# A change to a kernel

A Trainium2 kernel in raw Bass. Each change is traced through the code before it is run; then its result is given, and at the end why.

## The inputs

From the reference program:

~~~python
D_MODEL = 1024
BATCH = 1
SEQ = 256
DEPTH = 2
DN_HEADS = 8
DN_DK = 128
DN_DV = 128
DN_CONV = 4
DN_CHUNK = 64
SB_HEADS = 8
SB_DH = 64
SB_BLOCK = 128
D_FF = 3584
N_EXPERTS = 8
TOP_K = 2
MOE_BLOCK = 128
EPS = 1e-6
N_DENSE = (DEPTH + 1) // 2
N_MOE = DEPTH // 2
N_BRANCH = 2
DN_QK = DN_HEADS * DN_DK
DN_V = DN_HEADS * DN_DV
SB_W = SB_HEADS * SB_DH
_WIDTHS = (2 * DN_QK + DN_V, DN_V, DN_HEADS, DN_HEADS, SB_W, SB_W, SB_W, N_BRANCH * D_MODEL)
IN_COLS = sum(_WIDTHS)
SPLIT_AT = tuple(int(s) for s in np.cumsum(_WIDTHS)[:-1])
DEPTH_2 = 1
N_MEM = 256
SSD_D_INNER = D_MODEL
SSD_HEAD_DIM = 64
SSD_HEADS = SSD_D_INNER // SSD_HEAD_DIM
SSD_GROUPS = 4
SSD_HEADS_PER_GROUP = SSD_HEADS // SSD_GROUPS
SSD_STATE = 128
SSD_CONV = 4
SSD_CHUNK = 128
SSD_CONV_DIM = SSD_D_INNER + 2 * SSD_GROUPS * SSD_STATE
DIL_PAIRS = ((128, 1), (512, 4), (2048, 16))
DIL_HEADS_PER_GROUP = 4
DIL_HEAD_DIM = 64
DIL_HEADS = len(DIL_PAIRS) * DIL_HEADS_PER_GROUP
MEM_HEADS = 4
OFF_Z = 0
def setup_inputs(seed=0):
    out = dict(first_inputs(seed))
    for name, value in second_inputs(seed + 1).items():
        if name != "x":
            out[name + "_2"] = value
    return out
def setup_inputs(seed=0):
    import zlib
    import numpy as np
    out = dict(_drawn_inputs(seed))
    spreads = {}
    factors = {'dn_out_norm': 2.702,
     'router_b': 3.534,
     'dil_q_norm_w_2': 5.625,
     'dil_k_norm_w_2': 4.982,
     'mem_norm_w_2': 5.187,
     'mem_q_norm_w_2': 7.384,
     'mem_k_norm_w_2': 6.007,
     'ssd_conv_b_2': 8.0,
     'ssd_d_2': 8.0,
     'ssd_norm_w_2': 5.355,
     'norm_ffn_w_2': 3.814}
    for name, (base, spread) in spreads.items():
        noise = np.random.default_rng([zlib.crc32(name.encode()), seed]).standard_normal(out[name].shape)
        drawn = base * np.exp(spread * noise) if base else spread * noise
        out[name] = __import__('jax').numpy.asarray(drawn.astype(out[name].dtype))
    for name, factor in factors.items():
        out[name] = (out[name] * factor).astype(out[name].dtype)
    return out
~~~

## The kernel

This version passes the check below. Parts that the changes do not touch are left out, as marked.

~~~python
from contextlib import ExitStack
import numpy as np
import concourse.bass as bass
from concourse import mybir
F32 = mybir.dt.float32
U32 = mybir.dt.uint32
I32 = mybir.dt.int32
F32R = mybir.dt.float32r
ALU = mybir.AluOpType
ACT = mybir.ActivationFunctionType
AX = mybir.AxisListType
P = 128
T = 256
TT = T // P
D = 1024
KC = D // P
EPS = 1e-6
NEG = -1.0e30
R = 3
# ... lines 20 to 25 left out
NE = 8
# ... lines 27 to 44 left out
NK = 128
# ... lines 46 to 105 left out
class Kern:
# ... lines 107 to 117 left out
        self.ps = ctx.enter_context(nc.psum_tensor("psum_all", [P, 8, 512], F32))
# ... lines 119 to 132 left out
    def issue(self, sp, upto):
        upto = min(upto, len(self.value))
        for name, g0, n, loads, each in self.groups:
            lo, hi = max(self.issued, g0), min(upto, g0 + n)
# ... lines 137 to 174 left out
    def signals(self, n):
        return [next(self.sems) for _ in range(n)]
# ... lines 177 to 193 left out
def half(ps, b):
    return ps[:, b // 2, (b % 2) * T:(b % 2) * T + T]
# ... lines 196 to 204 left out
        self.squared, self.summed, self.mean, self.root, self.inverse, self.normed, self.ready, self.made, self.split = signals
# ... lines 206 to 242 left out
def project(k, name, src, norm, parts, h, dest, ahead=R, conv=None, extra=None):
    H = 2
    HALF = SLOT // 2
    with ExitStack() as ctx:
# ... lines 247 to 253 left out
        with k.stage(name) as st:
            block = st.block
            nm.begin(st.signals(9), half(k.ps, 12))
            high_made, low_made, copied, scaled, step, convolved, done = st.signals(7)
# ... lines 258 to 278 left out
            def _(pe):
                nm.sums(pe)
                for i, (g, blk) in enumerate(panels):
                    if i >= R:
                        pe.wait_ge(copied, i - R + 1)
                    hi = high[:, i % H].rearrange("p (c n) -> p c n", c=KC)
                    lo = k.low[:, g % R].rearrange("p (c n) -> p c n", c=KC)
# ... lines 286 to 373 left out
def place_rows(ps, rows, p0=0):
# ... lines 375 to 386 left out
def prologue(k):
    a = k.a
    with ExitStack() as ctx:
# ... lines 390 to 392 left out
        with k.stage("prologue") as st:
            block = st.block
            in_tables, in_rows, in_x, rows_zero, turned, moved, exp_a = st.signals(7)
# ... lines 396 to 465 left out
class ModulationSums:
# ... lines 467 to 492 left out
    def units(self, dve, s):
        if s + 1 >= len(self.upto):
            return
        for u in range(self.upto[s], self.upto[s + 1]):
            dve.wait_ge(self.arrived[u % self.n_buf], 16 * (u // self.n_buf + 1))
            for e in range(2):
                self.chunk(dve, u // 4, 2 * (u % 4) + e, self.buf[:, u % self.n_buf, e])
# ... lines 500 to 550 left out
def rms(k, name, src, out, scale, shift=None, upto=0):
    with ExitStack() as ctx:
        sq = k.sb(f"sq_{name}", [P, KC, T], ctx=ctx)
        rs = k.sb(f"rs_{name}", [P, T], ctx=ctx)
        with k.stage(name) as st:
            block = st.block
            squared, summed, mean, root, chain, done = st.signals(6)
# ... lines 558 to 629 left out
def delta_heads(k, l, gcol, grow, bcol, brow):
    n, ia, w, rows = DNH, 2 * l, k.wba[:, l], 16
    x = k.proj[:, Q0:Q0 + 16]
    with ExitStack() as ctx:
# ... lines 634 to 640 left out
        with k.stage(f"delta_heads{l}") as st:
            block = st.block
            projected, biased, act_chain, logged, dve_chain, sums, turned, turned_out, spread, moved, has_beta, cleared = st.signals(12)
            squared, summed, mean, root, inverse, unit_spread, unit = st.signals(7)
# ... lines 645 to 735 left out
def delta_rule(k, l):
    H = DNH
    SYS = [(c, hh) for c in range(TT) for hh in (0, 4)]
    with ExitStack() as ctx:
# ... lines 740 to 754 left out
        with k.stage(f"delta_products{l}") as st:
            block = st.block
            turned, taken, multiplied, spread, decayed, chain, facs, facs_e, in_level, ends, parted = st.signals(11)
# ... lines 758 to 819 left out
        with k.stage(f"delta_inverse{l}") as st:
            block = st.block
            masked, right, copied, both, updated = st.signals(5)
# ... lines 823 to 953 left out
    with ExitStack() as ctx:
        sq = k.sb(f"sq_out{l}", [P, 8, T], ctx=ctx)
        rs = k.sb(f"rs_out{l}", [P, T], ctx=ctx)
        with k.stage(f"delta_norm{l}") as st:
            block = st.block
            squared, summed, mean, root, inverse, spreaded, weighed, done = st.signals(8)
# ... lines 960 to 994 left out
def to_tokens(k, name, blk0, n, out):
    with k.stage(name) as st:
        turned, moved = st.signals(2)
# ... lines 998 to 1012 left out
class StickBreaking:
    W = T + P
    H = SBH
# ... lines 1016 to 1115 left out
def branches(k, name, parts, gates, wout, gate, ahead=R, H=2):
# ... lines 1117 to 1121 left out
    with ExitStack() as ctx:
# ... lines 1123 to 1134 left out
        with k.stage(name) as st:
            block = st.block
            opened, made, taken, chain, source_made, source_split, high_made, low_made, merged_made, merged_split = st.signals(10)
# ... lines 1138 to 1316 left out
class DenseSwiglu:
# ... lines 1318 to 1323 left out
    def bound(self, pe, first):
        for b in range(4):
            mm = pe.matmul(self.k.ps[:, 4 + b, :], self.zero[:, 0:P], self.zero[:], start=first, stop=not first,
                           skip_group_check=True)
        return mm
    def products(self, pe, it):
# ... lines 1330 to 1343 left out
        for j in range(4):
            pe.wait_ge(self.hidden, it * 4 + (j + 2))
            for d in range(KC):
                mm = pe.matmul(self.acc[d], w2[:, j, d * P:(d + 1) * P], self.hid[:, j], start=False, stop=False,
                               skip_group_check=True)
# ... lines 1349 to 1377 left out
def ffn(k, norm, gate):
    F = FF // 512
    HALF = SLOT // 2
    with ExitStack() as ctx:
# ... lines 1382 to 1390 left out
        with k.stage("ffn") as st:
# ... lines 1392 to 1394 left out
            zeroed, high_made, low_made, silued, gated, hid_made, hid_split, out_done, added = st.signals(9)
# ... lines 1396 to 1423 left out
            def _(pe):
# ... lines 1425 to 1432 left out
                def up(u):
                    for h in range(2):
                        if u > 0:
                            pe.wait_ge(gated, 2 * (u - 1) + h + 1)
                        for q in range(2):
                            pe.wait_ge(low_made, count(q, h, u))
                            hi, lo = (t[:, q, h].rearrange("p (c n) -> p c n", c=KC) for t in (high, low))
# ... lines 1440 to 1447 left out
                def down(u):
                    for h in range(2):
                        pe.wait_ge(low_made, count(2, h, u))
                        pe.wait_ge(hid_split, 2 * u + h + 1)
                        hi, lo = (t[:, 2, h].rearrange("p (b n) -> p b n", b=2) for t in (high, low))
                        for j in range(2):
                            for d in range(KC):
                                for w, x in ((hi, hid_high), (hi, hid_low), (lo, hid_high)):
                                    mm = pe.matmul(acc[d], w[:, j, d * P:(d + 1) * P], x[:, u % 2, 2 * h + j], start=False, stop=False,
                                                   skip_group_check=True)
# ... lines 1458 to 1544 left out
def moe(k, gate, weight, gathered, scatter, largest):
    F = FF // 512
    rounds = NE * F
    with ExitStack() as ctx:
# ... lines 1549 to 1555 left out
        with k.stage("moe") as st:
            block = st.block
            zeroed, out_done, added, w1_used, w3_used, down_used, *dense = st.signals(10)
            silued, hidden, turned, turned_high, copied, out_moved, tokens_high, tokens_in = st.signals(8)
            high_made, low_made = st.signals(R), st.signals(R)
# ... lines 1561 to 1613 left out
            def _(pe):
# ... lines 1615 to 1620 left out
                with pe.If(tokens <= P):
                    def up(e, f):
# ... lines 1623 to 1625 left out
                        for q in range(2):
                            pe.wait_ge((silued, hidden)[q], it + 1)
                            hi = high[:, q].rearrange("p (c n) -> p c n", c=KC)
                            lo = k.low[:, q].rearrange("p (c n) -> p c n", c=KC)
                            for c in range(KC):
                                if c % 4 == 0:
                                    pe.wait_ge(low_made[q], it * 2 + (c // 4 + 1))
# ... lines 1633 to 1637 left out
                    def turn(e, f):
                        it = e * F + f
                        pe.wait_ge(hidden, it + 2)
                        pe.wait_ge(copied, it + 1)
# ... lines 1642 to 1644 left out
                    def down(e, f):
                        it = e * F + f
                        pe.wait_ge(copied, it + 2)
                        if f == 0:
                            pe.wait_ge(out_moved, e + 1)
                        hi = high[:, 2].rearrange("p (b n) -> p b n", b=4)
                        lo = k.low[:, 2].rearrange("p (b n) -> p b n", b=4)
                        for j in range(4):
                            if j % 2 == 0:
                                pe.wait_ge(low_made[2], it * 2 + (j // 2 + 1))
# ... lines 1655 to 1675 left out
            def _(act):
# ... lines 1677 to 1679 left out
                with act.If(tokens <= P):
                    act.sem_inc(silued, 1)
                    act.sem_inc(out_moved, 1)
                    def split(q, it):
                        for h in range(2):
                            act.wait_ge(k.moe_in[q][h], it * 16 + (16 * F + 16))
                            act.activation(high[:, q, h * HALF:(h + 1) * HALF], k.ring[:, q, h * HALF:(h + 1) * HALF],
                                           ACT.Copy).then_inc(high_made[q], 1)
# ... lines 1688 to 1718 left out
            def _(dve):
                tokens = dve.value_load(largest[0:1, 0:1], min_val=0, max_val=T)
                dve.sem_inc(down_used, 4)
                with dve.If(tokens > P):
                    dve.sem_inc(mlp.hidden, 1)
                    over(dve, lambda e, it: mlp.gates(dve, e, it))
                with dve.If(tokens <= P):
                    dve.sem_inc(hidden, 1)
                    dve.sem_inc(turned, 1)
                    dve.sem_inc(copied, 1)
                    def split(q, it):
                        for h in range(2):
                            part = slice(h * HALF, (h + 1) * HALF)
                            dve.wait_ge(high_made[q], it * 2 + (h + 1))
                            dve.tensor_tensor(k.low[:, q, part], k.ring[:, q, part], high[:, q, part].bitcast(F32),
                                              ALU.subtract).then_inc(low_made[q], 1)
# ... lines 1735 to 1739 left out
                    def turned_part(it):
                        dve.wait_ge(turned_high, it + 1)
                        dve.tensor_tensor(turned_l[:], k.ps[:, 2, :].rearrange("p (j t) -> p j t", j=4), turned_h[:].bitcast(F32),
                                          ALU.subtract).then_inc(copied, 1)
# ... lines 1744 to 1760 left out
def router(k, weight, gathered, scatter, largest):
    with ExitStack() as ctx:
# ... lines 1763 to 1769 left out
        chosen = k.sb("token_chosen", [P, TT, NE], ctx=ctx)
# ... lines 1771 to 1776 left out
        with k.stage("router") as st:
            block = st.block
            scored, chain, apart, exped, weighed, turned, turned_out, spread, moved = st.signals(9)
# ... lines 1780 to 1806 left out
            def _(dve):
# ... lines 1808 to 1814 left out
                dve.tensor_tensor(pr[:, :, 1], top[:, :, 1], top[:, :, 0], ALU.subtract).then_inc(apart, 1)
                dve.wait_ge(exped, 1)
# ... lines 1817 to 1822 left out
                dve.tensor_tensor(wt[:], wt[:], w2[:], ALU.add).then_inc(weighed, 1)
# ... lines 1824 to 1828 left out
            def _(act):
                act.wait_ge(apart, 1)
                act.activation(pr[:, :, 1], pr[:, :, 1], ACT.Exp).then_inc(exped, 1)
# ... lines 1832 to 1834 left out
                act.activation(weight[:], place_rows(k.ps, P)[:, 8:16], ACT.Copy).then_inc(moved, 1)
        with k.stage("dispatch") as st:
            block = st.block
            ranked, chain, selected, rows_turned, rows_moved, weights_turned, bank_free, filled, moved = st.signals(9)
# ... lines 1839 to 1842 left out
            def _(pe):
# ... lines 1844 to 1847 left out
                pe.matmul(k.ps[:, 0, 2 * NE:3 * NE], k.ones, chosen[:, 1], start=False, stop=True).then_inc(ranked, 1)
# ... lines 1849 to 1858 left out
                for c in range(KC):
# ... lines 1860 to 1862 left out
                    if c > 1:
                        pe.wait_ge(moved, c - 1)
# ... lines 1865 to 1871 left out
            def _(dve):
                link = Chain(dve, chain)
                dve.wait_ge(ranked, 1)
# ... lines 1875 to 1883 left out
            def _(act):
# ... lines 1885 to 1889 left out
                for c in range(KC):
                    b = 6 if c % 2 == 0 else 2
                    act.wait_ge(filled, c + 1)
                    act.activation(gathered[:, :, c * P:(c + 1) * P], k.ps[:, b:b + 2, :].rearrange("p b (e s) -> p (b e) s", e=4), ACT.Copy).then_inc(moved, 1)
def memory_keys(k, mk, mv):
    with ExitStack() as ctx:
        mt = k.sb("memT", [P, KC, T], ctx=ctx)
        with ExitStack() as c2:
            rows = k.sb("mem_rows", [P, TT, D], ctx=c2)
            with k.stage("memory_load") as st:
                block = st.block
                in_mem, turned, moved = st.signals(3)
# ... lines 1902 to 1915 left out
                def _(act):
                    act.wait_ge(turned, 1)
                    act.activation(mt[:], place_rows(k.ps, P)[:, 0:KC], ACT.Copy).then_inc(moved, 1)
# ... lines 1919 to 1921 left out
        with k.stage("memory_k_move") as st:
            moved, = st.signals(1)
# ... lines 1924 to 1927 left out
            def _(act):
                act.activation(mk[:], k.proj[:, 0:6], ACT.Copy).then_inc(moved, 1)
        to_tokens(k, "memory_turn", 6, 6, mv)
def memory_unit(k, name, b0, w):
# ... lines 1932 to 1939 left out
    with ExitStack() as ctx:
# ... lines 1941 to 1943 left out
        with k.stage(name) as st:
            block = st.block
            squared, summed, mean, root, inverse, spreaded, done, paired = st.signals(8)
# ... lines 1947 to 1957 left out
            def _(pe):
# ... lines 1959 to 1961 left out
                mm.then_inc(summed, 1)
                pe.wait_ge(paired, 1)
                pe.wait_ge(inverse, 1)
                for b in range(6):
                    pe.matmul(half(k.ps, 8 + b), spread(b), rs[0:MH], start=True, stop=True).then_inc(spreaded, 1)
            @block.vector
            def _(dve):
                dve.wait_ge(summed, 1)
                dve.tensor_scalar(rs[0:MH], k.ps[0:MH, 0, 0:T], 1.0 / MD, EPS, ALU.mult, ALU.add).then_inc(mean, 1)
                dve.wait_ge(root, 1)
                dve.reciprocal(rs[0:MH], rs[0:MH]).then_inc(inverse, 1)
                for b in range(6):
# ... lines 1974 to 1976 left out
                    dve.scalar_tensor_tensor(x, x, k.col(w, b % 3, 1), half(k.ps, 8 + b), ALU.mult, ALU.mult).then_inc(done, 1)
def ssd(k):
    W = T + P
    with ExitStack() as ctx:
# ... lines 1981 to 1986 left out
        with k.stage("ssd_products") as st:
            block = st.block
            turned, multiplied, moved = st.signals(3)
# ... lines 1990 to 2003 left out
            def _(dve):
                dve.wait_ge(turned, 1)
                for i in range(TT):
                    src = place_rows(k.ps, P)[:, 0:8, i * P:(i + 1) * P].rearrange("p b (h e) -> p b h e", h=2)
                    dt = dtcol[:, i].rearrange("p (b h) -> p b h", b=8).unsqueeze(3).to_broadcast([P, 8, 2, 64])
                    dve.tensor_tensor(xdt[:, i].rearrange("p (b h e) -> p b h e", b=8, h=2), src, dt, ALU.mult).then_inc(moved, 1)
            @block.scalar
            def _(act):
                act.wait_ge(multiplied, 1)
                act.activation(cb[:], k.ps[:, 4:8, 0:W], ACT.Copy).then_inc(moved, 1)
        dec = k.sb("ssd_decay", [P, 4, W], ctx=ctx)
        with k.stage("ssd_heads") as st:
            block = st.block
            spread, placed, exped, chain, weights, out_ready, out_taken, opened = st.signals(8)
            H = SSH
# ... lines 2019 to 2022 left out
            def _(pe):
# ... lines 2024 to 2027 left out
                def mix(h):
# ... lines 2029 to 2034 left out
                    pe.matmul(o[:, P:T], xdt[:, 1, 64 * h:64 * h + 64], dec[:, h % 4, T:W], start=False, stop=True, skip_group_check=True).then_inc(out_ready, 1)
# ... lines 2036 to 2041 left out
            def _(dve):
                def place(h):
# ... lines 2044 to 2048 left out
                    dve.scalar_tensor_tensor(d[:, 0:P], r[:, 0:P], a0, k.neg_le, ALU.subtract, ALU.add).then_inc(placed, 1)
                    dve.tensor_scalar(d[:, P:T], r[:, P:T], a0, None, ALU.subtract).then_inc(placed, 1)
                    dve.scalar_tensor_tensor(d[:, T:W], r[:, P:T], a1, k.neg_le, ALU.subtract, ALU.add).then_inc(placed, 1)
                def times(h):
                    dve.wait_ge(exped, h + 1)
                    dve.tensor_tensor(dec[:, h % 4], dec[:, h % 4], cb[:, h // 4], ALU.mult).then_inc(weights, 1)
                def take(b):
                    dve.wait_ge(out_ready, 2 * b + 2)
                    dve.scalar_tensor_tensor(k.o[:, b], k.proj[:, XS0 + b], k.col("ssd_d", b, 1), k.ps[:, 4 + b % 2, 0:T],
                                             ALU.mult, ALU.add).then_inc(out_taken, 1)
# ... lines 2059 to 2066 left out
            def _(act):
                for h in range(H):
                    act.wait_ge(placed, 3 * h + 3)
                    act.activation(dec[:, h % 4], dec[:, h % 4], ACT.Exp).then_inc(exped, 1)
# ... lines 2071 to 2079 left out
def second_norms(k, masks, parts):
# ... lines 2081 to 2090 left out
    with ExitStack() as ctx:
# ... lines 2092 to 2102 left out
        with k.stage("second_norms") as st:
            block = st.block
            in_pos, in_masks, pos_f, positions, chain, angled, sined = st.signals(7)
# ... lines 2106 to 2136 left out
            def _(pe):
# ... lines 2138 to 2168 left out
                for b in range(4):
                    spread_mem(b, half(k.ps, (14, 15, 0, 1)[b])).then_inc(mem_spread, 1)
# ... lines 2171 to 2173 left out
                for b in range(4, 6):
                    spread_mem(b, half(k.ps, 2 + b - 4)).then_inc(mem_spread, 1)
                for g in range(SSG):
                    pe.matmul(half(k.ps, 4 + g), k.ident[:, SSD + g:SSD + g + 1].to_broadcast([P, P]), rs[:], start=True, stop=True).then_inc(ssd_spread, 1)
            @block.vector
            def _(dve):
# ... lines 2180 to 2187 left out
                link(dve.tensor_scalar(turn[:], turn[:], ROUND, None, ALU.add))
                link(dve.tensor_scalar(turn[:], turn[:], ROUND, None, ALU.subtract))
                for c in (PI_1, PI_2, PI_3):
                    link(dve.scalar_tensor_tensor(ang[:], turn[:], -c, ang[:], ALU.mult, ALU.add))
                dve.wait_ge(cleared, 1)
                for r0, n, bank, summed, count in ((DIL, 24, 0, dil_summed, 64), (SSD, SSG, 1, ssd_summed, 2 * P), (MEM, MH, 2, mem_summed, MD)):
                    dve.wait_ge(summed, 1)
                    dve.tensor_scalar(rs[r0:r0 + n], k.ps[r0:r0 + n, bank, 0:T], 1.0 / count, EPS, ALU.mult, ALU.add).then_inc(mean, 1)
                link(dve.tensor_scalar(sn[:], ang[:], PI_MAX, -PI_MAX, ALU.min, ALU.max))
                link(dve.tensor_scalar(cs[:], ang[:], float(np.pi / 2), None, ALU.add))
# ... lines 2198 to 2214 left out
                for b in range(4):
                    dve.wait_ge(mem_spread, b // 2 * 2 + 2)
                    unit_mem(b, half(k.ps, (14, 15, 0, 1)[b]))
                dve.wait_ge(sined, 2)
                for m in range(2):
# ... lines 2220 to 2224 left out
                    link(dve.tensor_tensor(y, y, tmp[:], ALU.add))
                for b in range(4, 6):
                    dve.wait_ge(mem_spread, 6)
                    unit_mem(b, half(k.ps, 2 + b - 4))
                dve.wait_ge(gated, 2)
                for b in range(8):
                    if b % 4 == 0:
                        dve.wait_ge(ssd_spread, b // 2 + 2)
                    dve.scalar_tensor_tensor(o[:, b], o[:, b], k.col("ssd_norm_2", b, 1), half(k.ps, 4 + b // 2), ALU.mult, ALU.mult).then_inc(ssd_done, 1)
class SoftmaxItems:
# ... lines 2235 to 2243 left out
    def begin(self, signals):
        (self.scored, self.taken, self.maxed, self.exped, self.chain, self.normed, self.turned, self.moved, self.mixed) = signals
        self.n_chain = 0
    def link(self, dve, ins):
        ins.then_inc(self.chain, 1)
        self.n_chain += 1
        dve.wait_ge(self.chain, self.n_chain)
# ... lines 2251 to 2254 left out
    def turn(self, pe, n):
        pe.wait_ge(self.normed, n + 1)
        if n:
            pe.wait_ge(self.moved, n)
# ... lines 2259 to 2261 left out
    def mix(self, pe, n):
        pe.wait_ge(self.moved, n + 1)
        self.mix_product(pe, n, self.pt).then_inc(self.mixed, 1)
    def largest(self, dve, n):
# ... lines 2266 to 2271 left out
        else:
            ins = dve.scalar_tensor_tensor(s[:, 0:w], self.scores[:, 0:w], self.scale, self.mask(n), ALU.mult, ALU.add)
# ... lines 2274 to 2278 left out
    def norm(self, dve, n):
        dve.wait_ge(self.exped, n + 1)
# ... lines 2281 to 2283 left out
        dve.tensor_scalar(s, s, r, None, ALU.mult).then_inc(self.normed, 1)
    def exp(self, act, n):
        act.wait_ge(self.maxed, n + 1)
        s = self.sc[:, n % 2, 0:self.width(n)]
        act.activation(s, s, ACT.Exp, bias=self.stats[:, 1, n % 2:n % 2 + 1], accum_out=self.stats[:, 2, n % 2:n % 2 + 1]).then_inc(self.exped, 1)
    def move(self, act, n):
# ... lines 2290 to 2292 left out
        act.activation(self.pt[:, 0:self.width(n)], self.turned_out[:, 0:self.width(n)], ACT.Copy).then_inc(self.moved, 1)
def attentions(k, mk, mv):
    with ExitStack() as ctx:
# ... lines 2296 to 2310 left out
        def mix(pe, n, pt):
            j, i = n // 2, n % 2
            r0 = 64 * (j % 2)
            out = half(k.ps, 12 + j // 2)[r0:r0 + 64, i * P:(i + 1) * P]
            for g in range(3):
                for kt in range(i + 1):
                    b = g * (i + 1) + kt
                    c0 = 64 * (4 * g + j)
                    mm = pe.matmul(out, vt[:, kt, c0:c0 + 64], pt[:, b * P:(b + 1) * P], start=(b == 0), stop=(b == 3 * (i + 1) - 1),
                                   skip_group_check=True)
# ... lines 2321 to 2323 left out
        def memory_score(pe, n, ps):
            pair, h, i = n // 4, n // 2 % 2, n % 2
            for m, (b, _, _, _) in enumerate(memory_pieces(n)):
# ... lines 2327 to 2329 left out
        def memory_mix(pe, n, pt):
            pair, h, i = n // 4, n // 2 % 2, n % 2
            for b, r0, nr, c0 in memory_pieces(n):
                out = half(k.ps, MEM_OUT[b])[r0:r0 + nr, i * P:(i + 1) * P]
                c = MD * (2 * pair + h) + c0
                for kt in range(2):
                    mm = pe.matmul(out, mv[:, kt, c:c + nr], pt[:, kt * P:(kt + 1) * P], start=(kt == 0), stop=(kt == 1),
                                   skip_group_check=True)
# ... lines 2338 to 2343 left out
        with k.stage("attentions") as st:
# ... lines 2345 to 2384 left out
            def _(act):
# ... lines 2386 to 2389 left out
                def take(pair):
                    act.wait_ge(mem.mixed, 4 * pair + 4)
                    for b in range(3):
                        act.activation(k.o[:, 10 + 3 * pair + b], half(k.ps, MEM_OUT[b]), ACT.Copy).then_inc(taken_out, 1)
# ... lines 2394 to 2414 left out
                for j in range(2):
                    act.activation(k.o[:, 8 + j], half(k.ps, 12 + j), ACT.Copy).then_inc(taken_out, 1)
PEER_RAW, PEER_HIGH, QUAD = 6, 3, 4
EXP_AT = 74
class PeerMemory:
    def __init__(self, k, ctx):
        self.k = k
        grid_at = -(-k.nc.sbuf_base // 32) * 32
        self.qt = k.nc.alloc_sbuf_tensor_at("peer_q", [P, 2 * PH, T], F32, offset=grid_at + 48 * 1024)
        project(k, "peer_queries", k.xT, (k.col("norm_ffn_2", 0, 8), None), [("peer_query", 4, 0)], k.h, self.qt, ahead=0)
        self.grid = k.sb("pair_grid", [P, NK, T], ctx=ctx)
        self.lists = k.sb("peer_lists", [P, 2, T], ctx=ctx)
        self.i2_minus = k.sb("peer_second_list", [P, T], F32R, ctx=ctx)
        self.ident, self.ones, self.iota = (k.sb(f"peer_{n}", [P, P], F32R, ctx=ctx) for n in ("ident", "ones", "iota"))
        def units(name, first, n, dt, shape=None):
            return k.nc.alloc_sbuf_tensor_at(name, shape or [P, n, D], dt, offset=k.ring_at + first * 4096)
# ... lines 2431 to 2438 stand in the diff
        self.coef_high = units("peer_coef_high", PEER_RAW + PEER_HIGH, 1, F32R, [P, 4, T])
        self.coef_low = units("peer_coef_low", PEER_RAW + PEER_HIGH + 1, 1, F32R, [P, 4, T])
        self.rows = k.nc.alloc_sbuf_tensor_at("out_rows", [P, TT, D], F32, offset=k.h_at)
        self.at = grid_at + 64 * 1024
        self.kn = self.place("peer_keys", [P, 2 * PH, P])
        self.kt = self.place("peer_keysT", [P, 2 * PH, NK])
        self.sc = self.place("peer_scores", [P, TT, 2 * PH, NK])
        self.at = grid_at + 104 * 1024
        self.v = self.place("peer_best", [P, TT, 2 * PH, TOPK])
        self.ix = self.place("peer_best_ix", [P, TT, 2 * PH, TOPK], U32)
        self.ixf = self.place("peer_best_ixf", [P, TT, 2 * PH, TOPK])
        self.top = self.place("peer_top", [P, TT, PH, TOPK])
        self.pos = self.place("peer_pos", [P, TT, PH, TOPK], U32)
        self.pa = self.place("peer_pos_a", [P, TT, PH, TOPK], U32)
# ... lines 2453 to 2458 left out
    def place(self, name, shape, dt=F32):
        t = self.k.nc.alloc_sbuf_tensor_at(name, shape, dt, offset=self.at)
        self.at += 4 * int(np.prod(shape[1:]))
        return t
    def load(self, sp, n):
        src = self.k.a["peer_down"][n] if n < NK else self.k.a["peer_up"][n - NK]
        sp.dma_start(self.raw[:, n % PEER_RAW], src).then_inc(self.k.experts_in[n % PEER_RAW], 16)
def loaded_units(n):
    return 16 * (n // PEER_RAW + 1)
def peer_scores(k, m):
    H = PH
    qt, kn, kt, sc = m.qt, m.kn, m.kt, m.sc
    with k.stage("peer_scores") as st:
        block = st.block
        in_keys, turned, moved, scored, scores_out, h_made, h_split = st.signals(7)
# ... lines 2474 to 2477 left out
        def _(sp):
            sp.dma_start(kn[:], k.a["peer_sub_keys_2"][0].rearrange("h c k d -> k (h c) d")).then_inc(in_keys, 16)
            for n in range(PEER_RAW):
# ... lines 2481 to 2484 left out
        def _(pe):
# ... lines 2486 to 2489 left out
            pe.wait_ge(moved, 1)
# ... lines 2491 to 2495 left out
        def _(act):
            act.activation(m.h_high[:], k.h, ACT.Copy).then_inc(h_made, 1)
            act.wait_ge(turned, 1)
            act.activation(kt[:], four(0), ACT.Copy).then_inc(moved, 1)
            for i in range(TT):
                act.wait_ge(scored, i + 1)
                act.activation(sc[:, i], four(4 * (1 - i)), ACT.Copy).then_inc(scores_out, 1)
        @block.vector
        def _(dve):
            dve.wait_ge(h_made, 1)
            dve.tensor_tensor(m.h_low[:], k.h, m.h_high[:].bitcast(F32), ALU.subtract).then_inc(h_split, 1)
            for dst, src, scale in ((m.ident, k.ident, 1.0), (m.ones, k.ones, 1.0), (m.iota, k.iota, 1.0 / P)):
                dve.tensor_scalar(dst[:], src, scale, None, ALU.mult).then_inc(h_split, 1)
def peer_values(k, m):
    H = PH
    v, ix, ixf, top, pos, pa, pf, key, stat, cand, hot = m.v, m.ix, m.ixf, m.top, m.pos, m.pa, m.pf, m.key, m.stat, m.cand, m.hot
    TURN_AT = 17 * PEER_RAW
# ... lines 2513 to 2519 stand in the diff
        @block.sync
        def _(sp):
            for n in range(PEER_RAW, NK + PEER_RAW):
                sp.wait_ge(summed, n - PEER_RAW + 1)
                m.load(sp, n)
# ... lines 2525 to 2535 stand in the diff
            with pe.Fori(0, TURN_AT // PEER_RAW) as it:
                for s in range(PEER_RAW):
                    product(pe, s, it)
            pe.wait_ge(chosen, 4)
            for n, src in enumerate((key[:, 0], key[:, 1], top[:])):
                for i in range(TT):
                    mm = pe.transpose(half(k.ps, 8 + n)[:, i * P:(i + 1) * P], src[:, i].rearrange("p h r -> p (h r)"), k.ident)
            mm.then_inc(turned, 1)
            for n in range(TURN_AT, NK):
# ... lines 2545 to 2551 stand in the diff
            for n in range(PEER_HIGH):
                high(n)
            for n in range(NK):
                if n == SCORES_END:
                    act.wait_ge(ranked, 1)
                if n == TURN_AT:
                    act.wait_ge(turned, 1)
                    act.activation(m.lists[:, 0], half(k.ps, 8), ACT.Copy).then_inc(moved, 1)
# ... lines 2560 to 2568 stand in the diff
        @block.vector
        def _(dve):
            link = Chain(dve, chain)
            def low(n):
# ... lines 2573 to 2578 stand in the diff
                link(dve.match_replace(src, vals[:, 0:8], src, -3.0e38))
                link(dve.max(vals[:, 8:16], src))
                link(dve.max_index(idx[:, 8:16], vals[:, 8:16], src))
            def rows(n):
                i, b = divmod(n, 2 * H)
                top16(m.sc[:, i, b], v[:, i, b], ix[:, i, b])
            def pairs(n):
                i, h = divmod(n, H)
                c = cand[:, h % 2]
                link(dve.tensor_tensor(c, col_bc(v[:, i, 2 * h], TOPK), row_bc(v[:, i, 2 * h + 1], TOPK), ALU.add))
                top16(c.rearrange("p a b -> p (a b)"), top[:, i, h], pos[:, i, h])
            flat = top[:].rearrange("p i h r -> p (i h) r")
            total = stat[:].rearrange("p i h -> p (i h)")
            f = hot[:].rearrange("p h r a -> p (h r) a")
# ... lines 2593 to 2597 left out
            def lift():
                link(dve.tensor_copy(stat[:], top[:, :, :, 0]))
                dve.tensor_tensor(flat, flat, col_bc(total, TOPK), ALU.subtract).then_inc(apart, 1)
            def norm():
                dve.wait_ge(exped, 1)
                link(dve.tensor_reduce(total, flat, AX.X, ALU.add))
                link(dve.reciprocal(stat[:], stat[:]))
                dve.tensor_tensor(flat, flat, col_bc(total, TOPK), ALU.mult).then_inc(normed, 1)
            def mark(n):
                side, i = divmod(n, TT)
                dve.wait_ge(chosen, n)
                link(dve.tensor_tensor(f, col_bc(pf[:, side, i].rearrange("p h r -> p (h r)"), TOPK), row_bc(k.iota[:, 0:TOPK], H * TOPK), ALU.is_equal))
            def take(n):
                side, i = divmod(n, TT)
                keys = ixf[:, i].rearrange("p (h c) r -> p h c r", c=2)[:, :, side, :].unsqueeze(2).to_broadcast([P, H, TOPK, TOPK])
                link(dve.tensor_tensor(hot[:], hot[:], keys, ALU.mult))
# ... lines 2614 to 2620 stand in the diff
                if n == 40:
                    dve.tensor_copy(ixf[:], ix[:]).then_inc(ranked, 1)
                    dve.wait_ge(ranked, 1)
                if 41 <= n < 73 and n % 2 == 1:
                    pairs((n - 41) // 2)
                if n == 73:
# ... lines 2627 to 2633 stand in the diff
                        mark((n - 77) // 6)
                    if (n - 77) % 6 == 2:
# ... lines 2636 to 2641 stand in the diff
    with k.stage("peer_grid") as st:
        block = st.block
        apart, squared, made_first, made_second, multiplied, weighed = st.signals(6)
        @block.gpsimd
        def _(pool):
            st.clear_last(pool)
        @block.scalar
        def _(act):
            def square(n):
                act.wait_ge(apart, n + 1)
                if n >= 4:
                    act.wait_ge(made_second, n - 3)
                act.activation(m.apart[:, n % 4], k.ps[:, 4 + n % 4, :], ACT.Square).then_inc(squared, 1)
            square(0)
            for n in range(N):
# ... lines 2657 to 2661 left out
                act.activation(m.second[:, n % 4].rearrange("p q j -> p (q j)"), m.apart[:, n % 4], ACT.Relu, bias=1.0,
                               scale=-1.0).then_inc(made_second, 1)
        @block.vector
        def _(dve):
# ... lines 2666 to 2673 left out
            for n in range(N):
# ... lines 2675 to 2677 left out
                z = m.grid[:, :, n * QUAD:(n + 1) * QUAD]
                dve.tensor_tensor(z, z, k.ps[:, n % 4, :].rearrange("p (q j) -> p j q", q=QUAD), ALU.mult).then_inc(weighed, 1)
        @block.tensor
        def _(pe):
            def distance(n):
# ... lines 2683 to 2685 left out
                pe.matmul(out, m.ident[:], col_bc(m.i2_minus[:, n * QUAD:(n + 1) * QUAD], NK), start=True, stop=False)
                pe.matmul(out, m.ones[:], row_bc(m.iota[:], QUAD), start=False, stop=True).then_inc(apart, 1)
# ... lines 2688 to 2690 left out
            for n in range(N):
# ... lines 2692 to 2697 left out
                for q in range(QUAD):
                    mm = pe.matmul(k.ps[:, n % 4, q * NK:(q + 1) * NK], m.first[:, n % 4, q], m.second[:, n % 4, q], start=True, stop=True)
                mm.then_inc(multiplied, 1)
def peer_mix(k, m, out):
    with ExitStack() as ctx:
        zrow = k.sb("zero_row", [1, P], ctx=ctx)
        with k.stage("peer_mix") as st:
            block = st.block
            zeroed, coef_high, coef_low, high_made, low_made, summed, out_done, moved, stored = st.signals(9)
# ... lines 2707 to 2713 left out
            def _(sp):
                for n in range(NK + PEER_RAW, 2 * NK):
                    sp.wait_ge(summed, n - NK - PEER_RAW + 1)
                    m.load(sp, n)
                for i in range(TT):
                    for d in range(2):
                        sp.wait_ge(moved, 2 * i + d + 1)
                        sp.dma_start(out[0, i * P:(i + 1) * P, d * 512:(d + 1) * 512], m.rows[:, i, d * 512:(d + 1) * 512]).then_inc(stored, 16)
                sp.wait_ge(stored, 16 * 2 * TT)
            def bound(pe, first):
                for b in range(4):
                    mm = pe.matmul(k.ps[:, 4 + b, :], zrow[:], k.ones[0:1, 0:1].to_broadcast([1, 512]), start=first, stop=not first,
                                   skip_group_check=True)
                return mm
            @block.tensor
            def _(pe):
                pe.wait_ge(zeroed, 1)
                bound(pe, True)
                for i in range(TT):
                    for c in range(KC):
                        pe.matmul(acc(i, c // 4)[:, (c % 4) * P:(c % 4 + 1) * P], k.xT[:, c, i * P:(i + 1) * P], k.ident,
                                  start=False, stop=False, skip_group_check=True)
                def unit(s, it):
                    n = it * 12 + s
                    pe.wait_ge(coef_low, n + 1)
                    pe.wait_ge(low_made, n + 1)
                    hi, lo = m.high[:, (NK + s) % PEER_HIGH], m.low[:, (NK + s) % PEER_RAW]
                    for i in range(TT):
                        ch = m.coef_high[:, s % 4, i * P:(i + 1) * P]
                        cl = m.coef_low[:, s % 4, i * P:(i + 1) * P]
                        for x, w in ((ch, hi), (ch, lo), (cl, hi)):
                            for d in range(2):
                                mm = pe.matmul(acc(i, d), x, w[:, d * 512:(d + 1) * 512], start=False, stop=False, skip_group_check=True)
                    mm.then_inc(summed, 1)
                with pe.Fori(0, NK // 12) as it:
                    for s in range(12):
                        unit(s, it)
                for s in range(NK % 12):
                    unit(s, NK // 12)
                bound(pe, False).then_inc(out_done, 1)
            @block.scalar
            def _(act):
                def high(n):
                    act.wait_ge(k.experts_in[(NK + n) % PEER_RAW], loaded_units(NK + n))
                    act.activation(m.high[:, (NK + n) % PEER_HIGH], m.raw[:, (NK + n) % PEER_RAW], ACT.Copy).then_inc(high_made, 1)
                def coef(n):
                    act.activation(m.coef_high[:, n % 4:n % 4 + 1], m.grid[:, n:n + 1], ACT.Copy).then_inc(coef_high, 1)
                for n in range(NK):
                    if n >= PEER_HIGH:
                        act.wait_ge(summed, n - PEER_HIGH + 1)
# ... lines 2764 to 2766 left out
                for i in range(TT):
                    for d in range(2):
                        act.activation(m.rows[:, i, d * 512:(d + 1) * 512], acc(i, d), ACT.Copy).then_inc(moved, 1)
            @block.vector
            def _(dve):
                for n in range(NK):
                    dve.wait_ge(coef_high, n + 1)
                    if n >= 4:
                        dve.wait_ge(summed, n - 3)
                    dve.tensor_tensor(m.coef_low[:, n % 4:n % 4 + 1], m.grid[:, n:n + 1], m.coef_high[:, n % 4:n % 4 + 1].bitcast(F32),
                                      ALU.subtract).then_inc(coef_low, 1)
                    dve.wait_ge(high_made, n + 1)
                    dve.tensor_tensor(m.low[:, (NK + n) % PEER_RAW], m.raw[:, (NK + n) % PEER_RAW], m.high[:, (NK + n) % PEER_HIGH].bitcast(F32),
                                      ALU.subtract).then_inc(low_made, 1)
def setup(k):
    a = k.a
    ring_at = -(-k.nc.sbuf_base // 32) * 32
    k.ring_at = ring_at
    k.ring = k.sb("weight_ring", [P, R, SLOT])
    k.low = k.nc.alloc_sbuf_tensor_at("weight_ring_low", [P, R, SLOT], F32R, offset=ring_at)
    k.xT = k.sb("residual", [P, KC, T])[:]
    k.h_at = -(-k.nc.sbuf_base // 32) * 32
# ... lines 2789 to 2924 left out
~~~

## The check

Each version is built for the chip and then run in the instruction-level simulator with its race detector on. The run must end, and the outputs must be finite and agree with the reference within bounds. A version can fail by a data race, a semaphore race, a deadlock, NaN or inf, wrong values, a read of memory that it has not written, or a refusal by the build. The simulator fills memory that was never written with NaN and refuses most reads of bytes that still belong to an earlier tile.

## Change 1, to the kernel above

~~~diff
--- before.py
+++ after.py
@@ -2431,8 +2431,9 @@
         self.raw = units("expert_rows", 0, PEER_RAW, F32)
         self.low = units("expert_rows_low", 0, PEER_RAW, F32R)
         self.high = units("expert_rows_high", PEER_RAW, PEER_HIGH, F32R)
-        self.h_high = units("peer_h_high", PEER_RAW + PEER_HIGH, 2, F32R, [P, KC, T])
-        self.h_low = k.nc.alloc_sbuf_tensor_at("peer_h_low", [P, KC, T], F32R, offset=k.h_at)
+        high_at = k.ring_at + (PEER_RAW + PEER_HIGH) * 4096
+        self.h_both = k.nc.alloc_sbuf_tensor_at("peer_h_both", [P, 2, (k.h_at - high_at) // 4], F32R, offset=high_at)
+        self.h_high, self.h_low = (self.h_both[:, n, 0:KC * T].rearrange("p (c t) -> p c t", c=KC) for n in range(2))
         self.first = units("peer_first", PEER_RAW, 2, F32, [P, 4, QUAD, NK])
         self.second = units("peer_second", PEER_RAW + 2, 2, F32, [P, 4, QUAD, NK])
         self.apart = units("peer_apart", PEER_RAW + 4, 2, F32, [P, 4, QUAD * NK])
@@ -2513,7 +2514,7 @@
     SCORES_END, LATE = 96 - 16, 104
     with k.stage("peer_values") as st:
         block = st.block
-        high_made, low_made, summed, gelued, chain, ranked, apart, exped, normed, chosen, turned, moved = st.signals(12)
+        high_made, low_made, summed, copied, joined, gelued, chain, ranked, apart, exped, normed, chosen, turned, moved = st.signals(14)
         @block.gpsimd
         def _(pool):
             st.clear_last(pool)
@@ -2525,11 +2526,11 @@
         def product(pe, s, it):
             n = it * PEER_RAW + s
             pe.wait_ge(low_made, n + 1)
-            pe.wait_ge(gelued, n + 1)
+            pe.wait_ge(joined, n + 1)
             for c in range(KC):
                 hi, lo = m.high[:, s % PEER_HIGH, c * P:(c + 1) * P], m.low[:, s, c * P:(c + 1) * P]
-                for q, (w, x) in enumerate(((hi, m.h_high), (hi, m.h_low), (lo, m.h_high))):
-                    mm = pe.matmul(half(k.ps, 2 * (s % 3)), w, x[:, c], start=(c == 0 and q == 0), stop=(c == KC - 1 and q == 2))
+                pe.matmul(k.ps[:, s % 3, :], hi, m.h_both[:, :, c * T:(c + 1) * T], start=(c == 0), stop=False, skip_group_check=True)
+                mm = pe.matmul(k.ps[:, s % 3, 0:T], lo, m.h_high[:, c], start=False, stop=(c == KC - 1), skip_group_check=True)
             mm.then_inc(summed, 1)
         @block.tensor
         def _(pe):
@@ -2545,7 +2546,6 @@
                 product(pe, n % PEER_RAW, n // PEER_RAW)
         @block.scalar
         def _(act):
-            act.sem_inc(gelued, 3)
             def high(n):
                 act.wait_ge(k.experts_in[n % PEER_RAW], loaded_units(n))
                 act.activation(m.high[:, n % PEER_HIGH], m.raw[:, n % PEER_RAW], ACT.Copy).then_inc(high_made, 1)
@@ -2560,9 +2560,11 @@
                     act.activation(m.lists[:, 1], half(k.ps, 10), ACT.Copy).then_inc(moved, 1)
                     act.activation(m.i2_minus[:], half(k.ps, 9), ACT.Copy, scale=-1.0).then_inc(moved, 1)
                 act.wait_ge(summed, n + 1)
+                act.activation(m.grid[:, n:n + 1], k.ps[:, n % 3, T:2 * T].unsqueeze(1), ACT.Copy).then_inc(copied, 1)
                 if n + PEER_HIGH < NK:
                     high(n + PEER_HIGH)
-                act.activation(m.grid[:, n:n + 1], half(k.ps, 2 * (n % 3)).unsqueeze(1), ACT.Gelu).then_inc(gelued, 1)
+                act.wait_ge(joined, n + 4)
+                act.activation(m.grid[:, n:n + 1], m.grid[:, n:n + 1], ACT.Gelu).then_inc(gelued, 1)
                 if n == EXP_AT:
                     act.wait_ge(apart, 1)
                     act.activation(top[:], top[:], ACT.Exp).then_inc(exped, 1)
@@ -2573,6 +2575,9 @@
                 dve.wait_ge(high_made, n + 1)
                 dve.tensor_tensor(m.low[:, n % PEER_RAW], m.raw[:, n % PEER_RAW], m.high[:, n % PEER_HIGH].bitcast(F32),
                                   ALU.subtract).then_inc(low_made, 1)
+            def join(n):
+                dve.wait_ge(copied, n + 1)
+                dve.tensor_tensor(m.grid[:, n], m.grid[:, n], k.ps[:, n % 3, 0:T], ALU.add).then_inc(joined, 1)
             def top16(src, vals, idx):
                 link(dve.max(vals[:, 0:8], src))
                 link(dve.max_index(idx[:, 0:8], vals[:, 0:8], src))
@@ -2614,7 +2619,10 @@
             def gather(n):
                 side, i = divmod(n, TT)
                 dve.tensor_reduce(key[:, side, i].rearrange("p h r -> p (h r)"), f, AX.X, ALU.add).then_inc(chosen, 1)
+            dve.sem_inc(joined, 3)
             for n in range(NK):
+                if n >= PEER_HIGH:
+                    join(n - PEER_HIGH)
                 low(n)
                 if n < 40 and n % 5 < 4:
                     rows(n // 5 * 4 + n % 5)
@@ -2627,7 +2635,7 @@
                     lift()
                 if n == 74:
                     places()
-                if n == EXP_AT + 2:
+                if n == EXP_AT + PEER_HIGH + 1:
                     norm()
                 if 77 <= n < 101:
                     if (n - 77) % 6 == 0:
@@ -2636,6 +2644,8 @@
                         take((n - 77) // 6)
                     if (n - 77) % 6 == 4:
                         gather((n - 77) // 6)
+            for n in range(NK - PEER_HIGH, NK):
+                join(n)
 def peer_grid(k, m):
     N = T // QUAD
     i1, g = m.lists[:, 0], m.lists[:, 1]
~~~

### Trace

1. The diff, hunk by hunk.
- PeerMemory: `h_high` and `h_low` become views of one `h_both` [P, 2, (h_at-high_at)/4] in F32R at `ring_at + 9*4096`.
- Signals: `copied` and `joined` are added, 12 to 14.
- `product`: it waits on `joined`; two matmuls per c write bank s%3, one of 512 columns and one of 0:T.
- ACT: `sem_inc(gelued, 3)` is removed. ACT copies columns T:2T to the grid row, waits `joined`, then runs Gelu in place.
- DVE: `join(n)` adds columns 0:T to the grid row; `sem_inc(joined, 3)` is added; join(n-3) precedes low(n), and three joins follow the loop.
- `norm` moves from trip 76 to trip 78.

2. Where do the views lie? A slot is viewed as four rows of 1024 (`b=4` in moe), so SLOT is 4096 floats and the ring is 48 KiB. `residual` adds 8 KiB, so h_at is ring_at + 56 KiB. high_at is ring_at + 36 KiB. The difference is 20 KiB, so a row has 5120 elements. Row 0 columns 0:2048 are ring_at + 36..44 KiB, the old `h_high`. Row 1 starts exactly at h_at, the old `h_low`. The tensor nominally covers `residual` and some bytes past h, but every access is bounded by `0:KC*T` or `c*T:(c+1)*T` with c at most 7, end 2048. No new byte is touched.

3. Who writes these bytes before PE reads them? `peer_scores` writes `m.h_high[:]` on ACT (`h_made`). DVE waits on it and writes `m.h_low[:]` over `k.h` at equal addresses, element by element, as before. `[:]` on a view and `.bitcast(F32)` are forms used elsewhere on APs. Both producers write F32R through the same tensor that the matmul reads. Raw loads fill units 0..5 and highs 6..8, so nothing in this stage writes units 9..10 or h.

4. Is the wide matmul legal? The moving operand is [P, 2, 256], 512 columns with an outer step of 5120 elements, inside a 16-bit step. Partitions come from dim 0. The output is 512 fp32, one 2 KiB bank, which the Trainium skill's PSUM page allows. The output is 2-D and the moving side 3-D with equal counts; whether the builder compares ranks is not visible, and the peer_grid line defining `out` is left out.

5. Does the accumulation hold? For c=0, the hi matmul with start=True clears the bank's bits, overwrites all 512 columns and sets their bits. The lo matmul with start=False finds bits set in 0:T and adds. c=1..7 add likewise. The end state: 0:T is hi·h_high + lo·h_high, and T:2T is hi·h_low. Their sum is the old three-product sum. Only 0:T gets stop=True. The PSUM page says `last_mm` has no observable effect, and both calls carry `skip_group_check=True`; a builder objection to T:2T cannot be read from the printed lines.

6. Bank reuse. Product 0, 1, 2 wait joined >= 1, 2, 3, met by `dve.sem_inc(joined, 3)`. Product 3 waits joined >= 4, which join(0) makes. join(0) waits copied >= 1, so ACT's read of bank 0 and then DVE's read are both complete before product 3 writes bank 0. In the middle, product 60 waits 61 = 3 + 58 joins, through join(57), bank 0. Last, product 127 waits 128, join(124), bank 1. ACT and DVE reads of one bank are separated by `copied`; no ACT read of that bank recurs until product n+3. Bank indices agree across the Fori because six is a multiple of three and 102 is 17·6. The transposes use banks 4 and 5.

7. Could different increments meet a `joined` wait? join(0) needs copied 1, hence summed 1, hence product 0, which passed joined 1 through the sem_inc. The standalone increment therefore precedes every join. All increments come from DVE in order.

8. The grid row. ACT writes row n and increments `copied`; join(n) waits n+1, reads and writes the row, and brings joined to n+4. ACT waits `joined, n + 4` and then runs Gelu. Each handoff has a completion semaphore, same-engine reuse included. Join has one PSUM input, shapes [P, T] throughout. The copy keeps [P, 1, T] on both sides.

9. Does ACT waiting on a join three DVE trips later deadlock? ACT trip 0: summed 1, copy, high(3), then joined 4. join(0) is at DVE trip 3, after low(0..2), whose highs were made before the ACT loop. join(0) needs only copied 1. In general, ACT at trip n needs DVE through low(n+2), whose high(n+2) is issued in ACT trip n-1; high(n+3) comes before the wait. Product n+1 needs low(n+1) and join(n-2), both earlier. At the end, trip 125 waits 129 = join(125), in the trailing loop, which needs copied 126. Trips 126 and 127 need joins 126 and 127 likewise. It closes.

10. What of `norm`? lift at trip 73 gives `apart`. ACT trip 74 reaches Exp only after joined 78, that is join(74), DVE trip 77. At old trip 76 the wait on `exped` would have blocked trip 77. At 78, join(74) has run, so Exp can proceed. Does moving it past mark(0) at 77 disturb data? mark writes hot from pf, take(0) at 79 reads hot and ixf; norm touches only top and stat. `places` is left out, but it stays at 74, before norm as before.

11. Who consumes normalized `top`? PE transposes it after chosen >= 4; the gathers come at 81, 87, 93, 99, all after norm at 78 on DVE's in-order queue, with linked waits between. The order survives.

12. The turn at 102. PE issues products 0..101, then waits chosen 4 (DVE trip 99). Trip 99 needs low(99) from high(99), ACT trip 96, and join(96). No dependence on `turned`. ACT trip 101 waits joined 105, join(101) at DVE trip 104, which needs high(103) and high(104) from trips 100 and 101: low(103) is enough. Then trip 102 waits `turned`, independent of later joins.

13. Do the grid rows alias live tables? With 32 `rows` calls PH is 8, so scores lie at grid_at + 80..96 KiB, rows 80..95. The new copy to row 80 still follows `act.wait_ge(ranked, 1)` at n = 80. Tables from row 104 are last read by PE before `turned`, and ACT passes that at trip 102. DVE joins write only after ACT's copy of the same row, so they inherit both waits.

14. Other slots. high(n+3) still follows summed n+1, which implies low(n) has read high slot n%3. The sync loads still wait `summed`. `gelued` now has no waiter; its last three increments had none before either. Fourteen signals are fewer than moe's 24.

15. Weighing: no race, cycle or missing term appears. The riskiest new access is PE's rewrite of bank n%3 after two readers, closed by `pe.wait_ge(joined, n + 1)` together with `dve.wait_ge(copied, n + 1)`. Residual doubt lies in builder treatment of the unstopped half and the 3-D moving operand. The forecast is a pass.

Verdict before the run: it passes the check (chance of passing: 84 in 100).

### Result

The version passed the check. It also gave the right result on a Trainium2 chip.

## Why change 1 passed

A near version read memory that it had not written, or went out of bounds:

~~~text
RuntimeError: Attempt to read data for sbuf tensor peer_h_both_21279 (id: 213) accessed memory that's potentially conflicting with
  - peer_h_high_21277 (line 2430, 
~~~

From that version to this one:

~~~diff
--- before.py
+++ after.py
@@ -2432,8 +2432,7 @@
         self.low = units("expert_rows_low", 0, PEER_RAW, F32R)
         self.high = units("expert_rows_high", PEER_RAW, PEER_HIGH, F32R)
-        self.h_high = units("peer_h_high", PEER_RAW + PEER_HIGH, 2, F32R, [P, KC, T])
-        self.h_low = k.nc.alloc_sbuf_tensor_at("peer_h_low", [P, KC, T], F32R, offset=k.h_at)
         high_at = k.ring_at + (PEER_RAW + PEER_HIGH) * 4096
         self.h_both = k.nc.alloc_sbuf_tensor_at("peer_h_both", [P, 2, (k.h_at - high_at) // 4], F32R, offset=high_at)
+        self.h_high, self.h_low = (self.h_both[:, n, 0:KC * T].rearrange("p (c t) -> p c t", c=KC) for n in range(2))
         self.first = units("peer_first", PEER_RAW, 2, F32, [P, 4, QUAD, NK])
         self.second = units("peer_second", PEER_RAW + 2, 2, F32, [P, 4, QUAD, NK])
@@ -2637,5 +2636,5 @@
                 if n == 74:
                     places()
-                if n == EXP_AT + 2:
+                if n == EXP_AT + PEER_HIGH + 1:
                     norm()
                 if 77 <= n < 101:
~~~

The easiest place to break is the operand of the wide product. PE reads `m.h_both[:, :, c * T:(c + 1) * T]`, while ACT and DVE write through `m.h_high` and `m.h_low`. The line `self.h_high, self.h_low = (self.h_both[:, n, 0:KC * T]...` makes both names views of the tensor that PE reads, so the writes and the read share one allocation. The addresses also fit: a row is 20 KiB, so row 0 starts at 36 KiB from `ring_at` and row 1 exactly at `k.h_at`.

The near version kept `peer_h_high` and `peer_h_low` as separate tensors over those bytes. Its message says that a read of `peer_h_both` conflicts with `peer_h_high`; the list is cut off, and `peer_h_low` likely follows. The deciding rule comes from the message and the check's statement: most reads, this matmul's among them, are refused where the bytes still belong to another tensor, equal address or not.

The near version also kept `norm` at trip 76. There `exped` needs ACT trip 74 to pass joined 78, which join(74) supplies only at DVE trip 77: a cycle by the code, not run to that point. `EXP_AT + PEER_HIGH + 1` is 78, after that join.

Bank n%3 is held by `pe.wait_ge(joined, n + 1)`, and join by `copied`.

The trace in hindsight. The forecast was right. Step 3 covers the decisive risk, noting that the producers write "through the same tensor that the matmul reads", though it does not state the ownership rule, and step 15 ranks bank reuse higher. Step 10 finds why `norm` had to move: 78 = 3 + 75 joins, so join(74) at trip 77. Recounted: product 60 needs join(57), product 127 needs join(124), and ACT trip 125 needs 129, join(125). The pass settles step 4's doubt about the 3-D moving operand and step 5's about the half without a stop, for the build and simulator; the chip's right result settles them there. Steps 4 and 10 touched left-out lines (`out` in the grid stage, `places`) and said so.

To carry over. When two buffers are merged so that one instruction reads both, check that every writer goes through views of that same tensor, not through older tensors at equal addresses. When a new wait makes one engine depend on later trips of another, recount every existing wait between them, as with `exped`.
